# A change to a kernel

A Trainium2 kernel in raw Bass. Each change is traced through the code before it is run; then its result is given, and at the end why.

## The inputs

From the reference program:

~~~python
D_MODEL = 1024
BATCH = 1
SEQ = 256
DEPTH = 2
CHUNK = 64
N_META = 16
Q_BLOCK = 128
PAD = Q_BLOCK - N_META
N_A_LAYERS = DEPTH // 2
N_B_LAYERS = DEPTH - N_A_LAYERS
RMS_EPS = 1e-6
GN_EPS = 1e-5
ROPE_THETA = 10000.0
MASK_VALUE = -1e30
RET_HEADS = 4
RET_QK_DIM = D_MODEL // RET_HEADS
RET_V_DIM = 2 * D_MODEL // RET_HEADS
RET_IN = 2 * RET_HEADS * RET_QK_DIM + 2 * RET_HEADS * RET_V_DIM
MLA_HEADS = 8
MLA_NOPE = 128
MLA_ROPE = 64
MLA_V = 128
MLA_Q_RANK = 768
MLA_KV_RANK = 512
FFN_HIDDEN = ((8 * D_MODEL + 3 * 256 - 1) // (3 * 256)) * 256
DEPTH_2 = 1
H_A = 8
HD_A = 64
W_A = H_A * HD_A
MOBA_BLOCK = 256
MOBA_TOPK = 3
Q_CHUNK = 64
NUM_BUCKETS = 32
MAX_EXACT = NUM_BUCKETS // 2
MAX_DISTANCE = 128
H_B = 4
HD_B = 128
W_B = H_B * HD_B
CONV_K = 4
DN_CHUNK = 64
N_GROUPS = 4
EXPERTS_PER_GROUP = 8
TOPK_IN_GROUP = 2
D_FF_EXPERT = 256
D_IN = 3 * W_A + 4 * W_B + 2 * H_B + 2 * D_MODEL
N_MOD = 6
EPS = 1e-6
NEG = -1e30
_drawn_inputs = setup_inputs
def setup_inputs(seed=0):
    out = dict(first_inputs(seed))
    for name, value in second_inputs(seed + 1).items():
        if name != "x":
            out[name + "_2"] = value
    return out
def setup_inputs(seed=0):
    import zlib
    import numpy as np
    out = dict(_drawn_inputs(seed))
    spreads = {}
    factors = {'norm_mix_g': 3.749,
     'norm_ffn_g': 4.391,
     'ret_gn_g': 8.0,
     'mla_norm_kv_g': 8.0,
     'mla_kv_a_norm_g': 8.0,
     'mla_q_a_norm_g': 8.0,
     'rel_bias_2': 3.152,
     'final_norm_w_2': 7.78,
     'norm1_w_2': 8.0,
     'norm2_w_2': 4.781,
     'b_mod_2': 3.458,
     'onorm_w_2': 8.0,
     'b_rg_2': 8.0,
     'b_re_2': 23.304}
    for name, (base, spread) in spreads.items():
        noise = np.random.default_rng([zlib.crc32(name.encode()), seed]).standard_normal(out[name].shape)
        drawn = base * np.exp(spread * noise) if base else spread * noise
        out[name] = jnp.asarray(drawn.astype(out[name].dtype))
    for name, factor in factors.items():
        out[name] = (out[name] * factor).astype(out[name].dtype)
    return out
~~~

## The kernel

This version passes the check below. Parts that the changes do not touch are left out, as marked.

~~~python
import numpy as np
import concourse.bass as bass
from concourse import mybir
from concourse.alu_op_type import AluOpType as ALU
from contextlib import ExitStack
F32 = mybir.dt.float32
F32R = mybir.dt.float32r
I32 = mybir.dt.int32
ACT = mybir.ActivationFunctionType
AX = mybir.AxisListType
D = 1024
KD = 8
NMETA = 16
NX = 256
NT = NMETA + NX
HID = 2816
KH = HID // 128
TILES = ((0, 16), (16, 144), (144, 272))
# ... lines 19 to 24 left out
def dense_plan():
# ... lines 26 to 43 left out
    for layer in range(2):
# ... lines 45 to 56 left out
        w13 = [(f"w{a}_{layer}", m) for m in range(KH) for a in (1, 3)]
# ... lines 58 to 64 left out
    first = {"z": 24, "g": 28, "q": 0, "k": 4}
    for i, c in enumerate(ORDER):
        if c == "v":
            outer(8, [("w_in", m) for m in range(8, 12)])
        else:
            serial("w_in", 8, [first[c] + ORDER[:i].count(c)])
# ... lines 71 to 87 left out
CST = (("ident", 128), ("ones", 128), ("sel4", 4), ("cos_r", NT), ("sin_r", NT), ("perm", 128), ("cos_m", NT), ("sin_m", NT),
       ("mask", 144 + NT))
NTAB = 128 + 2 * NT + 144 + NT
SC = 192.0 ** -0.5
COFF, NC = offsets(CST)
C3 = (("upper", 128), ("block", 128), ("m_lo", 128), ("m_up", 128), ("lev2", 128), ("lev4", 128), ("lev8", 128),
      ("lev16", 128), ("lev32", 128), ("lev64", 128))
C3OFF, NC3 = offsets(C3)
R6 = {"cb": 36, "v4": 2, "r4": 2, "t4": 2, "L": 72, "gm": 2,
      "ge": 8, "gs": 2, "ohg": 8, "tmp4": 8, "mn": 2, "mn8": 8, "tmp": 64, "sel": 64, "m1": 8, "m2": 8, "oh1": 64,
# ... lines 98 to 105 stand in the diff
STEPS = (1, 1, 1, 1, 2, 1, 1)
class Queue:
    def __init__(self, sem):
        self.sem, self.count, self.items, self.seen, self.clock = sem, 0, [], {}, 0.0
    def wait(self, *after):
        for tok in after:
            if tok is None:
                continue
            if isinstance(tok, list):
                self.wait(*tok)
                continue
# ... lines 117 to 136 left out
def width(ap):
    n = 1
    for k in ap.shape[1:]:
# ... lines 140 to 147 left out
class Ring:
# ... lines 149 to 151 left out
    def load(self, slot, out, in_, *after):
# ... lines 153 to 155 left out
        self.busy[0] = max(self.busy[0], self.queue.clock + 1.0) + width(out) * out.shape[0] * 4 / 360e3
# ... lines 157 to 162 left out
class Program:
    def __init__(self, nc, ctx, io):
# ... lines 165 to 168 left out
        self.bank = [ctx.enter_context(nc.psum_tensor(f"bank{i}", [128, 512], F32)) for i in range(8)]
        self.bank_free = [[] for _ in range(8)]
# ... lines 171 to 175 left out
    def place(self, name, free, at, dtype=F32):
# ... lines 177 to 182 left out
    def columns(self, n):
# ... lines 184 to 186 left out
        return self.col[:, self.col_at - n:self.col_at]
    def now(self):
        return [(q.sem, q.count) for q in (self.pe, self.act, self.dve, self.pool)]
    def mm(self, out, lhsT, rhs, start, stop, *after, last=False):
        f = lambda e: e.matmul(out, lhsT, rhs, start=start, stop=stop)
        n, rows = width(out), out.shape[0]
        if rhs.dtype == F32R:
            cost = max(0.107, n * 0.000425)
        else:
            cost = max(0.213, n * 0.0017) * (1.0 if rows > 64 or n < 256 else 0.52 if rows > 32 else 0.27)
        return self.pe.do(f, *after, cost=cost) if last else self.pe.silent(f, *after, cost=cost)
    def tr(self, out, in_, ident, *after, last=False):
        f = lambda e: e.transpose(out, in_, ident)
        return self.pe.do(f, *after, cost=0.11) if last else self.pe.silent(f, *after, cost=0.11)
    def a(self, out, in_, func, *after, scale=1.0, bias=None, accum=None):
        kw = {"scale": scale}
        if bias is not None:
            kw["bias"] = bias
        if accum is not None:
            kw["accum_out"] = accum
        self.table(func)
        return self.act.do(lambda e: e.activation(out, in_, func, **kw), *after,
                           cost=0.1 + width(out) * 0.00083 + 0.09 * (bias is not None) + 0.09 * (not isinstance(scale, float)))
# ... lines 210 to 217 left out
    def stt(self, q, out, x, s, y, op0, op1, *after):
        return q.do(lambda e: e.scalar_tensor_tensor(out=out, in0=x, scalar=s, in1=y, op0=op0, op1=op1), *after,
                    cost=0.065 + min(width(out), 64) * 0.001 + width(out) * 0.00104)
# ... lines 221 to 229 left out
    def spawn(self, lane, *gens):
        for g in gens:
            self.lanes.setdefault(lane, []).append([g, None])
# ... lines 233 to 258 left out
    def polls(self):
        for _ in range(STEPS[self.phase]):
# ... lines 261 to 266 left out
    def need(self, given, *lanes):
        while not given():
# ... lines 269 to 297 left out
    def raw_halves(self, c):
        for half in range(2):
            w = slice(CW // 2 * half if c + half else CW // 4, CW // 2 * half + CW // 2)
            self.raw_in[c, half] = self.raw_ring.load(c + (NRAW if half else 0), self.raw[c][:, w],
                                                      self.io["ws"][c][:, w])
    def first(self):
        w = slice(0, CW // 4)
        t = self.raw_ring.load(NRAW + 2, self.raw[0][:, w], self.io["ws"][0][:, w])
        def cut():
            u = self.a(self.whi[0][:, w], self.raw[0][:, w], ACT.Copy, t)
            self.lo_done["first"] = self.tt(self.dve, self.wlo[0][:, w], self.raw[0][:, w],
                                            self.whi[0][:, w].bitcast(F32), ALU.subtract, u)
        return cut
    def split_hi(self, c, half):
        if c < self.nchunk:
            free = self.pe_done[c - NHI] if c >= NHI else None
            w = slice(CW // 2 * half if c + half else CW // 4, CW // 2 * half + CW // 2)
            self.hi_done[c, half] = self.a(self.whi[c % NHI][:, w], self.raw[c % NRAW][:, w], ACT.Copy,
                                           self.raw_in[c, half], free)
    def split_lo(self, c, half):
        if c < self.nchunk:
            free = self.pe_done[c - NLO] if c >= NLO else None
            w = slice(CW // 2 * half if c + half else CW // 4, CW // 2 * half + CW // 2)
# ... lines 321 to 323 left out
    def tile(self, bank, n, xhi, xlo, start, stop, *after, last=False):
# ... lines 325 to 328 left out
        ready = self.lo_done[(c, t // 8) if self.tile_at > 3 else "first"]
# ... lines 330 to 332 left out
        last = last or t == CH - 1
# ... lines 334 to 347 left out
    def wide(self, banks, x, done):
        for k in range(len(x)):
# ... lines 350 to 354 left out
            for i, b in enumerate(banks):
                s = slice(128 * i, 128 * i + 128)
                self.until(tok, self.lo_done[c, t // 8])
                self.mm(self.bank[b][:, :], hi[:, s], wh, k == 0, False, tok, self.lo_done[c, t // 8],
                        self.bank_free[b] if k == 0 else None)
                self.mm(self.bank[b][:, :], lo[:, s], wh, False, False)
                got = self.mm(self.bank[b][:, :], hi[:, s], wl, False, end, last=True)
                if end:
                    done(i, b, got)
                self.polls()
            self.advance(4, got)
    def group(self, bank, n, x, done):
        for k in range(len(x)):
            hi, lo, tok = self.wanted(x, k)
            end = k == len(x) - 1
            got = self.tile(bank, n, hi, lo, k == 0, end, self.bank_free[bank] if k == 0 else None, tok, last=end)
            if not end:
                self.polls()
        done(bank, got)
# ... lines 374 to 378 left out
    def groups(self, banks, n, x, done, at=None):
        toks = []
        for k in range(len(x)):
# ... lines 382 to 385 left out
            for b in banks:
                got = self.tile(b, n, hi, lo, k == 0, end, self.bank_free[b] if k == 0 else None, tok, last=end)
# ... lines 388 to 391 left out
        for i, b in enumerate(banks):
            done[i](b, toks[i])
        self.polls()
    def split(self, hi, lo, x, *after, q=None, g=None):
        q = q or self.dve
        if g is None:
            t = self.a(hi, x, ACT.Copy, *after)
            return self.tt(q, lo, x, hi.bitcast(F32), ALU.subtract, t)
        t = self.a(hi, x, ACT.Copy, *after, scale=g)
        return self.stt(self.dve, lo, x, g, hi.bitcast(F32), ALU.mult, ALU.subtract, t)
    def cut(self, parts, k, hi, lo, x, *after, g=None, then=None):
        t = self.a(hi, x, ACT.Copy, *after, scale=1.0 if g is None else g)
        def rest():
# ... lines 405 to 407 left out
            else:
                u = self.stt(self.dve, lo, x, g, hi.bitcast(F32), ALU.mult, ALU.subtract, t)
# ... lines 410 to 412 left out
        self.spawn("lo", rest())
class Norm:
    def __init__(self, p, acc, sq, n, count, eps):
        self.p, self.acc, self.sq, self.n, self.count, self.eps = p, acc, sq, n, count, eps
        self.k, self.last = 0, None
    def add(self, x, *after):
        p, n = self.p, self.n
        if self.k == 0:
            self.last = self.read = p.tt(p.pool, self.acc[:, 0:n], x, x, ALU.mult, *after)
        else:
            s = self.read = p.tt(p.pool, self.sq[:, 0:n], x, x, ALU.mult, *after, self.last)
            self.last = p.tt(p.pool, self.acc[:, 0:n], self.acc[:, 0:n], self.sq[:, 0:n], ALU.add, s)
        self.k += 1
    def fast(self, x, sqs, *after):
        p, n = self.p, self.n
        if self.k == 0:
            self.last = p.tt(p.pool, self.acc[:, 0:n], x, x, ALU.mult, *after)
            self.added = [None, None]
        else:
            i = self.k % 2
            s = p.tt(p.pool, sqs[i][:, 0:n], x, x, ALU.mult, *after, self.added[i])
# ... lines 434 to 440 stand in the diff
        cuts = TILES if n == NT else ((0, 128), (128, 256))
        w = len(cuts)
# ... lines 443 to 450 stand in the diff
        yield x
        y = spread(p, out, bank, r, cuts, x)
        given(done, y, r, x)
def spread(p, out, bank, r, cuts, *after):
    o = p.bank[bank]
    for i, (a, b) in enumerate(cuts):
        t = p.mm(o[:, a:b], r[0:b - a, i:i + 1].to_broadcast([b - a, 128]), p.ident[0:b - a, 0:b - a], True, True,
                 *after, p.bank_free[bank] if i == 0 else None, last=i == len(cuts) - 1)
    t = p.cp(p.dve, out, o[:, 0:cuts[-1][1]], t)
    p.bank_free[bank] = [t]
    return t
def rsqrt(p, out, v, tmp, *after):
# ... lines 463 to 466 left out
    t = p.stt(d, tmp, tmp, -10.0 / 3.0, tmp, ALU.add, ALU.mult, t)
    t = p.stt(d, out, tmp, 5.0, out, ALU.add, ALU.mult, t)
    t = p.tt(d, tmp, out, out, ALU.mult, t)
    t = p.stt(d, tmp, tmp, -27.0 / 1024.0, v, ALU.mult, ALU.mult, t)
    return p.stt(d, out, tmp, 0.5625, out, ALU.add, ALU.mult, t)
def layer0(p):
    io, dve, pool, bank, free = p.io, p.dve, p.pool, p.bank, p.bank_free
    at = p.scratch
    both = []
    for n, size in (("q1", NT), ("q2", NT), ("k1", NT), ("k2", NT)):
        pair = []
        for i in range(2):
            t, at = p.place(f"{n}_{i}", [size], at)
            pair.append(t)
        both.append(pair)
    vraw, at = p.place("vraw", [4, NT], at)
    vtok, at = p.place("vtok", [3, 512], at)
    PT, at = p.place("PT", [NDEC], at)
# ... lines 485 to 493 left out
    for i in range(2):
        t, bt = p.place(f"dec{i}", [NDEC], bt)
# ... lines 496 to 514 left out
    x, R, acc = p.xa, p.R, p.acc
# ... lines 516 to 518 left out
    norm = Norm(p, p.acc, p.sq, NT, D, 1e-6)
    xs = []
    p.first_cut()
    for k in range(KD):
        norm.fast(h[:, k, :], (p.sq, sq), hin[k])
# ... lines 524 to 526 left out
            p.split_hi(k // 4, k // 2 % 2)
            p.split_lo(k // 4, k // 2 % 2)
    p.split_hi(2, 0)
    p.split_hi(2, 1)
    p.raw_load(4)
    p.raw_load(5)
    box0 = {}
    past = {"z": 0, "v": 0}
    def factor(done, rdone, r, tok):
        p.acc_free = done
# ... lines 537 to 543 stand in the diff
    z_done = None
    vt_done = None
    zs = [None] * 16
    attn_q = [None] * 4
    def rope(hd, which, banks, ready):
        y1, y2 = both[2 * which][hd % 2], both[2 * which + 1][hd % 2]
        nonlocal rt_free
        free_y = attn_q[hd - 2] if hd >= 2 else None
        P1, P2 = bank[banks[0]][:, 0:NT], bank[banks[1]][:, 0:NT]
        r = [rt[:, i, :] for i in range(4)]
        a = p.tt(dve, r[0], P1, CR[:, :], ALU.mult, ready[0], box0["C"], rt_free)
        b = p.tt(dve, r[1], P2, SR[:, :], ALU.mult, ready[1], box0["S"])
        c = p.tt(dve, r[2], P1, SR[:, :], ALU.mult)
        d = p.tt(dve, r[3], P2, CR[:, :], ALU.mult)
        free[banks[0]], free[banks[1]] = [c], [d]
        t1 = p.tt(pool, y1[:, :], r[0], r[1], ALU.subtract, a, b, free_y)
        t2 = p.tt(pool, y2[:, :], r[2], r[3], ALU.add, c, d, free_y)
        rt_free = [t1, t2]
        return [t1, t2]
    def attention(hd, box):
        nonlocal o_done, z_done, vt_done
        q = both[0][hd % 2], both[1][hd % 2]
# ... lines 566 to 587 stand in the diff
        if hd + 2 < 4:
            dec_in.append(s_dec.load(hd % 2, dec[hd % 2][:, :], io["dec"][hd + 2], pt[2]))
        for m in range(4):
# ... lines 591 to 604 stand in the diff
        past["v"] = hd + 1
        yield [*vt, *pt]
# ... lines 607 to 618 stand in the diff
            tmv.append(s)
            yield None
        yield tmv
        v = rs[:, 0, :]
        t = p.ts(dve, v, mv[:, :, 1], 1e-5, None, ALU.add, None, tmv, z_done)
        t = rsqrt(p, rs[:, 1, :], v, rs[:, 2, :], t)
        t = p.stt(dve, rs[:, 3, :], mv[:, :, 0], -1.0, rs[:, 1, :], ALU.mult, ALU.mult, t)
        tn = []
        for i, (a, b) in enumerate(TILES):
            u = p.a(on[0:b - a, i, :], bank[ob[i]][0:b - a, :], ACT.Identity, t, z_done,
                    scale=rs[0:b - a, 1, i:i + 1], bias=rs[0:b - a, 3, i:i + 1])
            free[ob[i]] = [u]
            tn.append(u)
        gn = p.g("gn_g")
        for m in range(4):
            yield lambda: None if box["g"][m] is None else [*tn, box["g"][m]]
            bk = (4, 5, 6, 7)[m]
            for i, (a, b) in enumerate(TILES):
                t = p.tr(bank[bk][:, a:b], on[0:b - a, i, 128 * m:128 * m + 128], p.ident[0:b - a, 0:b - a],
                         tn[i], free[bk] if i == 0 else None, last=i == 2)
            f = 4 * hd + m
            z = zt[:, m % 2, :]
            t = p.stt(dve, z, bank[bk][:, 0:NT], gn[:, f:f + 1], sg[:, m, :], ALU.mult, ALU.mult, t,
                      box["g"][m], zs[f - 2][2] if f >= 2 else None)
            free[bk] = [t]
# ... lines 644 to 647 left out
    for hd in range(4):
        box = {"v": [None] * 4, "g": [None] * 4}
# ... lines 650 to 652 left out
        def value(m, b):
            def evac_v(b, tok):
                t = p.a(vraw[:, m, :], bank[b][:, 0:NT], ACT.Copy, tok, vt_done)
# ... lines 656 to 658 left out
        if hd == 0:
# ... lines 660 to 662 left out
            p.need(lambda: "C" in box0, "norm")
# ... lines 664 to 668 left out
        box["qk"] = [tq, rope(hd, 1, (2, 3), (ready[2], ready[3]))]
        if hd == 0:
            p.need(lambda: "Rtok" in box0, "norm")
        p.spawn("attention", attention(hd, box))
# ... lines 673 to 676 left out
        for m in range(4):
            def evac_g(b, tok):
                t = p.tt(dve, gm[:, b % 2, :], bank[b][:, 0:NT], R[:, :], ALU.mult, tok,
# ... lines 680 to 684 left out
    xs, norm = residual(p, zs, NT, 0, [(p.xa, "norm_ffn0", 0)])
    p.drain("lo")
    return xs[0], norm
def residual(p, x, n, c0, nexts):
    norm = Norm(p, p.acc, p.sq, n, D, 1e-6)
    xs = [Parts(KD, "lo") for _ in nexts]
    def evac(m, b, tok):
        hm = p.h[:, m, c0:c0 + n]
        t = p.tt(p.dve, hm, p.bank[b][:, 0:n], hm, ALU.add, tok, p.h_in[m])
        p.bank_free[b] = [t]
        norm.add(hm, t, p.acc_free)
        for i, ((hi, lo), g, skip) in enumerate(nexts):
# ... lines 697 to 702 left out
    return xs, norm
def ffn(p, xs, norm, n, c0, nexts, at):
    dve, pool, bank, free = p.dve, p.pool, p.bank, p.bank_free
# ... lines 706 to 712 left out
    R = p.R[:, 0:n]
    ts = [None] * KH
    box = {}
    prod = [None] * KH
    def evac(m, which, b, tok):
        i = m % 2
        p.need(lambda: "R" in box, "norm")
        if which == 0:
            t = p.tt(dve, m1[:, i, :], bank[b][:, 0:n], R, ALU.mult, tok, box["R"], prod[m - 2] if m > 1 else None)
            free[b] = [t]
            box[m] = p.a(s1[:, i, :], m1[:, i, :], ACT.Silu, t)
        else:
            t = p.tt(dve, m3[:, i, :], bank[b][:, 0:n], R, ALU.mult, tok, prod[m - 2] if m > 1 else None)
# ... lines 726 to 730 left out
    def factor(done, rdone, r, tok):
        p.acc_free, box["R"] = done, rdone
    p.spawn("norm", norm.finish(R, 6, factor, KD))
# ... lines 734 to 736 left out
    p.spawn("mod", mod.slabs())
# ... lines 738 to 755 left out
def layer1(p, xq, xkv, norm):
    io, dve, pool, bank, free = p.io, p.dve, p.pool, p.bank, p.bank_free
# ... lines 758 to 768 left out
    vt, at = p.place("vt", [3, 1024], at)
# ... lines 770 to 776 left out
    pt0, _ = p.place("pt0", [2, NX], p.acc2_at)
# ... lines 778 to 787 left out
    R = p.R
    box = {}
    cs = []
    def factor(name):
        def given(done, rdone, r, tok):
            p.acc_free, box[name], box[name, "col"] = done, rdone, (r, tok)
        return given
    p.spawn("norm", norm.finish(R[:, :], 7, factor("R"), KD))
    norm2 = Norm(p, p.acc, p.sq, NT, 512, 1e-6)
    ckv, cq = Parts(4, "lo"), Parts(6, "lo")
    def evac_kva(m, b, tok):
        i = m % 2
        p.need(lambda: "R" in box, "norm")
        p.need(lambda: m < 2 or ckv[m - 2], "lo")
        t = p.tt(dve, ct[:, i, :], bank[b][:, 0:NT], R[:, :], ALU.mult, tok, box["R"],
                 [ckv[m - 2][2], cs[m - 2]] if m > 1 else None)
        free[b] = [t]
# ... lines 805 to 808 left out
    p.spawn("norm", norm2.finish(R2[:, :], 6, factor("R2"), 4))
# ... lines 810 to 812 left out
        free[b] = [t]
# ... lines 814 to 824 left out
    def evac_kr(b, tok):
        pend["kr"] = rope(kr[:, :], b, NT, 0, R[:, :], tok, tab_in)
# ... lines 827 to 829 left out
    def evac_qa(m, b, tok):
# ... lines 831 to 835 left out
        t = p.tt(dve, ct[:, i, 0:NX], bank[b][:, 0:NX], R[:, NMETA:NT], ALU.mult, tok, x()[2],
                 cs[m + 2] if m < 2 else cs3[m - 2])
        free[b] = [t]
# ... lines 839 to 843 left out
    p.spawn("norm", norm3.finish(R3[:, :], 7, factor("R3"), 6))
# ... lines 845 to 848 left out
    def values():
        for half in range(2):
            for hh in range(4):
                h = 4 * half + hh
                yield lambda: vin.get(h)
                for i, (a, b) in enumerate(TILES):
                    t = p.tr(bank[4 + i][0:b - a, 128 * hh:128 * hh + 128], vr[:, h % 2, a:b], p.ident, vin[h],
                             free[4 + i] if hh == 0 else None, last=i == 2 or hh == 3)
                    if hh == 3:
                        box[f"vt{i}"] = t
                vfree[h % 2] = t
                vcount[0] = h + 1
                if hh == 3:
                    p.need(lambda: ("R2", "col") in box, "norm")
                    for i, (a, b) in enumerate(TILES):
                        u = p.a(vt[0:b - a, i, 512 * half:512 * half + 512], bank[4 + i][0:b - a, :], ACT.Copy,
                                box[f"vt{i}"], box["R2", "col"][1],
                                scale=box["R2", "col"][0][0:b - a, i:i + 1])
                        free[4 + i] = [u]
                        vdone[half, i] = u
    def evac_v(h, b, tok):
# ... lines 870 to 874 left out
        vin[h] = p.a(vr[:, h % 2, :], bank[b][:, 0:NT], ACT.Copy, tok, vfree[h % 2])
        free[b] = [vin[h]]
        if h == 0:
            p.spawn("values", values())
# ... lines 879 to 884 left out
    def attend(h):
# ... lines 886 to 895 left out
        for i, (o, n) in enumerate(((0, 144), (144, 272))):
# ... lines 897 to 899 left out
        free[b] = [tm[1]]
        t = p.ts(dve, mx[:, i2, 2:4], mx[:, i2, 0:2], -SC, None, ALU.mult, None, *tm)
        te = []
        for i, (o, n) in enumerate(((0, 144), (144, 272))):
# ... lines 904 to 908 left out
        for i, (o, n) in enumerate(((0, 144), (144, 272))):
# ... lines 910 to 912 left out
        p.tr(bank[6][:, 0:128], ex[:, i2, 16:144], p.ident, tn[0], free[6])
        p.tr(bank[7][0:16, 0:128], ex[:, i2, 0:16], p.ident, free[7])
        p.tr(bank[6][:, 128:256], ex[:, i2, 160:288], p.ident, tn[1])
        p.tr(bank[6][:, 256:384], ex[:, i2, 288:416], p.ident)
        t = p.tr(bank[7][0:16, 128:256], ex[:, i2, 144:160], p.ident, last=True)
        ptf[i2] = t
        a1 = p.a(pt1[:, i2, :], bank[6][:, 0:384], ACT.Copy, t, box.get(("pv", i2)))
        a0 = p.cp(dve, pt0[0:16, i2, :], bank[7][0:16, 0:NX], t, box.get(("pv", i2)))
        free[6], free[7] = [a1], [a0]
        yield [a0, a1]
        ve = vt[:, :, 128 * h:128 * h + 128]
# ... lines 924 to 928 left out
        u = p.a(oh[:, h, :], sc[:, 0:256], ACT.Copy, t)
        w = p.tt(dve, ol[:, h, :], sc[:, 0:256], oh[:, h, :].bitcast(F32), ALU.subtract, u)
        free[b] = [w]
        os_[h] = (oh[:, h, :], ol[:, h, :], w)
    for pr in range(4):
        b0 = 0
        for e in range(2):
            def evac_kn(b, tok):
                h = 2 * pr + e
                p.need(lambda: "R2" in box, "norm")
# ... lines 939 to 941 left out
        def evac_qr(b, tok):
            p.need(lambda: "R3" in box, "norm")
            pend["qr"] = rope(qr[:, pr, :], b, NX, NMETA, R3[:, :], tok, box["R3"])
# ... lines 945 to 953 left out
        p.spawn("even", attend(2 * pr))
        p.spawn("odd", attend(2 * pr + 1))
    xs, norm = residual(p, os_, NX, NMETA, [(p.xa, "norm_ffn1", 0)])
    p.drain("lo")
    return xs[0], norm
class Modulation:
# ... lines 960 to 967 left out
        self.inn, self.free, self.summed = {}, {}, None
# ... lines 969 to 981 left out
    def slabs(self):
        p = self.p
        bank = p.bank[7]
        while self.step < self.limit:
# ... lines 986 to 990 left out
            for c in (slice(0, 512), slice(512, 1024)):
                if k == 0:
                    t = p.a(w[:, c], w[:, c], ACT.Copy, self.inn[i], self.silu, scale=s)
                else:
                    t = p.stt(p.dve, w[:, c], w[:, c], s, prev[:, c], ALU.mult, ALU.add, self.inn[i], self.silu,
# ... lines 996 to 1002 left out
            if k == 7:
                for q in range(2):
                    o = 64 * (r % 2) + 32 * q
                    t = p.mm(bank[o:o + 32, :], p.ones[:, 0:32], w[:, 512 * q:512 * q + 512], True, True, self.summed,
                             p.bank_free[7], last=q == 1)
                self.free[i] = t
                self.load(i + 4)
                if r % 2:
                    t = p.a(self.out[:, :], bank[:, :], ACT.Copy, t)
# ... lines 1012 to 1015 left out
                    c = slice(8 * r - 8, 8 * r + 8)
# ... lines 1017 to 1019 left out
                    p.bank_free[7] = [t]
# ... lines 1021 to 1026 left out
def bias_table(p, at):
# ... lines 1028 to 1033 left out
    t = p.mm(p.bank[7][0:8, 0:384], rb[0:32, 0:8], rb[0:32, 8:392], True, True, t1, t2, p.bank_free[7], last=True)
    t = p.stt(p.dve, row[0:8, :], p.bank[7][0:8, 0:384], 8.0, rb[0:8, 392:776], ALU.mult, ALU.add, t)
    p.bank_free[7] = [t]
# ... lines 1037 to 1040 left out
def final_residual(p, ts):
    n = NX
    na, nb = Norm(p, p.acc, p.sq, n, D, 1e-6), Norm(p, p.acc2, p.sq2, n, D, 1e-6)
    xs, xd = Parts(KD, "lo"), [None] * KD
    hi, lo = p.xd
    def evac(m, b, tok):
        hm = p.h[:, m, NMETA:NT]
        t = p.tt(p.dve, hm, p.bank[b][:, 0:n], hm, ALU.add, tok)
        p.bank_free[b] = [t]
        na.add(hm, t, p.acc_free)
        read = na.read
# ... lines 1052 to 1061 left out
def modulation_columns(p):
# ... lines 1063 to 1071 left out
    def shift(*after):
        two = m[:, 0:8].unsqueeze(2).to_broadcast([128, 8, 2])
        w = p.a(hi[:, :, NX:NX + 2], two, ACT.Copy, *p.mod_done, *after)
        return p.tt(p.dve, lo[:, :, NX:NX + 2], two, hi[:, :, NX:NX + 2].bitcast(F32), ALU.subtract, w)
    p.shift = shift
def block2(p, xs, xd, na, nb, ex):
    io, dve, pool, bank, free = p.io, p.dve, p.pool, p.bank, p.bank_free
# ... lines 1079 to 1089 left out
    sd, at = p.place("convt", [4, NX], at)
# ... lines 1091 to 1105 left out
    vat, _ = p.place("vat", [2, 512], p.acc2_at)
    sm, ct = p.place("sma", [2, 384], vf_at)
    bias = [p.place("bias0", [NX], ct)[0]]
    pt, ct = p.place("pta", [2, 384], kq_at)
# ... lines 1110 to 1114 left out
    yah, _ = p.place("yah", [4, NX], eg_at, F32R)
    yal, _ = p.place("yal", [4, NX], end_at, F32R)
    oT, _ = p.place("oT", [4, NX], s0)
    oss, _ = p.place("oss", [2, 2, NX], s0 + 4096)
    ybh, _ = p.place("ybh", [4, NX], s0 + 12288, F32R)
    ybl, _ = p.place("ybl", [4, NX], s0 + 8192, F32R)
    bas, _ = p.place("bas", [NX], p.xa_at + 16 * NX * 4)
    gates, _ = p.place("gates", [16, NX], p.xa_at)
# ... lines 1123 to 1133 left out
    box = {}
    R, Rp = rr[:, 0:NX], rr[:, NX:2 * NX]
# ... lines 1136 to 1138 left out
        for i, acc in enumerate((p.acc2, p.acc2, p.acc, p.acc)):
# ... lines 1140 to 1146 left out
        free[7] = [b]
# ... lines 1148 to 1155 left out
        free[7] = [box["R"]]
# ... lines 1157 to 1162 left out
    done = [0]
# ... lines 1164 to 1184 left out
    def evac_conv(kind, i, b, tok, first=False):
# ... lines 1186 to 1209 left out
    tmp, _ = p.place("h1tmp", [4, NX], s0)
# ... lines 1211 to 1213 left out
        after = [xd[k], box.get(("sf", i)), start, box["RR"]]
# ... lines 1215 to 1247 left out
    free[0] = [x]
# ... lines 1249 to 1261 left out
        free[b] = [t["z", i]]
# ... lines 1263 to 1265 left out
        free[b] = [gt[i]]
# ... lines 1267 to 1274 left out
        free[b] = [dn[key]]
    def evac_va(i, b, tok):
        dn["v", i] = p.a(vat[:, i, :], bank[b][:, :], ACT.Copy, tok, p.acc_free, box["R"], start)
        free[b] = [dn["v", i]]
# ... lines 1279 to 1293 left out
        free[b] = [half[i]]
# ... lines 1295 to 1297 left out
        free[b] = [x]
# ... lines 1299 to 1317 left out
def moba(p, e, d, qa, ka, vat, bias, biases, sm, mx, pt, yah, yal, ya, dn):
    dve, bank, free = p.dve, p.bank, p.bank_free
    b, r = 4 + e, slice(64 * e, 64 * e + 64)
    spans = ((0, 128), (128, 256))
    tr = pv = None
# ... lines 1323 to 1332 left out
    for hp in range(4):
# ... lines 1334 to 1343 left out
        free[b] = [tm[1]]
# ... lines 1345 to 1359 left out
        tr = p.tr(bank[b][:, 256:384], sm[:, e, 256:384], p.ident, last=True)
        ev = p.a(pt[:, e, :], bank[b][:, 0:384], ACT.Copy, tr, pv, room)
        free[b] = [ev]
# ... lines 1363 to 1368 left out
        free[b] = [w]
# ... lines 1370 to 1378 left out
class Delta:
# ... lines 1380 to 1386 left out
        dve, pool, bank, free, tk = p.dve, p.pool, p.bank, p.bank_free, m["tk"]
# ... lines 1388 to 1397 left out
        free[7] = [a2]
# ... lines 1399 to 1425 left out
        free[7], free[6] = [x0], [x1]
# ... lines 1427 to 1434 left out
    def normalise(self, which):
        p, m, t = self.p, self.m, self.t
        dve, pool, bank, free = p.dve, p.pool, p.bank, p.bank_free
        kq, ss = m["kq"], m["ss"]
        for pair in range(2):
# ... lines 1440 to 1447 left out
            col, x = self.lengths(b, ss, ds, 1.0, 4e-6)
# ... lines 1449 to 1461 left out
    def lengths(self, b, ss, ds, a, c):
# ... lines 1463 to 1466 left out
        col = p.columns(12)
        x = p.ts(p.dve, col[:, 0:4], p.bank[b][:, 0:4], a, c, ALU.mult, ALU.add, x)
        p.bank_free[b] = [x]
# ... lines 1470 to 1484 left out
        dve, bank, free = p.dve, p.bank, p.bank_free
# ... lines 1486 to 1496 left out
        free[b] = [t["kd", i]]
# ... lines 1498 to 1503 left out
        free[b] = [t["vb", i]]
    def matrices(self, i):
        p, m, t = self.p, self.m, self.t
        dve, pool, bank, free = p.dve, p.pool, p.bank, p.bank_free
# ... lines 1508 to 1511 left out
        PT = m["PTd"]
# ... lines 1513 to 1532 left out
        free[b4] = [b_]
        b_ = p.a(PT[:, i, :, :], PT[:, i, :, :], ACT.Exp, b_)
        a = p.tt(dve, m["N"][:, i, :, :], four(bank[b6][:, :]), DD, ALU.mult, a, y, p.scratch_free)
        free[b6] = [a]
# ... lines 1537 to 1544 left out
        free[b6] = [t["PT", i]]
# ... lines 1546 to 1549 left out
        free[b4] = [z]
# ... lines 1551 to 1553 left out
        dve, pool, bank, free = p.dve, p.pool, p.bank, p.bank_free
# ... lines 1555 to 1564 left out
        free[b4] = [b]
# ... lines 1566 to 1592 left out
        free[b4] = [t["U", i]]
        t["w", i] = p.cp(dve, Bm, four(bank[b6][:, :]), y)
        free[b6] = [t["w", i]]
    def scan(self):
        p, m, t = self.p, self.m, self.t
        dve, pool, bank, free = p.dve, p.pool, p.bank, p.bank_free
        U, wT, vn, kq, PT = m["N"], m["Bm"], m["Tt"], m["kq"], m["PTd"]
# ... lines 1600 to 1640 left out
    def output(self, pr):
        p, m, t = self.p, self.m, self.t
        dve, pool, bank, free = p.dve, p.pool, p.bank, p.bank_free
# ... lines 1644 to 1649 left out
        col, x = self.lengths(b4, s2, [s], 4.0 / 128, 4e-6)
# ... lines 1651 to 1653 left out
        free[b4] = [y]
# ... lines 1655 to 1661 left out
        free[b] = [d]
def router_in(p):
    p.wr, _ = p.place("wr6", [288], p.rv_at)
    p.c6, _ = p.place("c6", [200], p.xa_at + 16384)
# ... lines 1666 to 1670 left out
class Experts:
# ... lines 1672 to 1682 left out
        self.xr, _ = p.place("xr6", [4, NX], p.acc2_at)
# ... lines 1684 to 1704 left out
        self.xs, _ = p.place("xs6", [1024], A)
        self.yg, _ = p.place("yg6", [1024], A)
# ... lines 1707 to 1733 left out
    def project(self, ms):
        p = self.p
        io, dve, pool, bank, free = p.io, p.dve, p.pool, p.bank, p.bank_free
# ... lines 1737 to 1744 left out
        norm = Norm(p, p.acc, p.sq, NX, D, 1e-6)
        tr = {}
# ... lines 1747 to 1772 left out
        free[7] = [self.cb]
        p.groups([0, 1, 2, 3], NX, ms, [lambda b, tok, m=m: evac(m, b, tok) for m in range(4)])
        gone = p.now()
        for _ in range(2):
# ... lines 1777 to 1786 left out
        self.norm = norm
        while self.load(("up", "out"), *p.now()[:3], norm.last):
            if self.next >= len(self.slots):
                break
    def route(self):
        p, v = self.p, self.v
        dve, pool, bank, free = p.dve, p.pool, p.bank, p.bank_free
# ... lines 1794 to 1797 left out
        for t in range(2):
            a = p.mm(bank[4][:, t:t + 1], p.acc[:, 128 * t:128 * t + 128], p.ones[:, 0:1], True, True,
                     self.norm.last, free[4] if t == 0 else None, last=t == 1)
        a = p.ts(dve, v("v4"), bank[4][:, 0:2], 1.0 / D, 1e-6, ALU.mult, ALU.add, a)
        free[4] = [a]
        a = r4 = rsqrt(p, v("r4"), v("v4"), v("t4"), a)
        r = [v("r4")[:, t:t + 1] for t in range(2)]
        h0 = p.a(self.hi[:, 0, :], self.x2tok[:, 0, :], ACT.Copy, a, self.tok, scale=r[0])
        x1 = p.a(self.xs[:, :], self.x2tok[:, 1, :], ACT.Copy, scale=r[1])
        h1 = p.a(self.hi[:, 1, :], self.xs[:, :], ACT.Copy, x1)
        l1 = p.tt(pool, self.lo[:, 1, :], self.xs[:, :], self.hi[:, 1, :].bitcast(F32), ALU.subtract, h1)
        for k in range(KD):
            b = k // 4
            x = p.mm(bank[b][:, 128 * (k % 4):128 * (k % 4) + 128],
                     p.modc[:, 40 + k:41 + k].to_broadcast([128, 128]), p.ident, True, True,
                     free[b] if k % 4 == 0 else None, last=k % 4 == 3)
            if k % 4 == 3:
                self.g2 = p.a(self.g2r[:, 512 * b:512 * b + 512], bank[b][:, :], ACT.Copy, x)
                free[b] = [self.g2]
        lg = s2("L", 36)
        for t in range(2):
            a = p.stt(dve, lg[:, t, :], bank[6 + t][:, 0:36], v("r4")[:, t:t + 1], v("cb"), ALU.mult, ALU.add, a,
# ... lines 1820 to 1828 left out
        def groups():
# ... lines 1830 to 1833 left out
            b = p.stt(dve, s2("tmp4", 4), s2("tmp4", 4), -100.0, iota4, ALU.mult, ALU.add, b, self.c_in)
# ... lines 1835 to 1839 left out
        def first(oh, x, mx, a):
# ... lines 1841 to 1844 left out
            t = p.stt(dve, flat("tmp"), flat("tmp"), -100.0, iota8, ALU.mult, ALU.add, t, self.c_in)
# ... lines 1846 to 1849 left out
        oh1 = first("oh1", le, "m1", a)
        next(side, None)
        x = p.stt(dve, wide("sel"), wide("oh1"), -3e38, le, ALU.mult, ALU.add, oh1)
        m2 = first("oh2", wide("sel"), "m2", x)
# ... lines 1854 to 1859 left out
        x = p.mm(bank[4][:, 32:64], p.ones, M[:, 0:32], False, True, last=True)
        p.mm(bank[5][:, 0:32], p.ones, M[:, 0:32], True, False, free[5])
        y = p.mm(bank[5][:, 0:32], p.ones, M[:, 32:64], False, True, last=True)
        a = p.ts(dve, v("pos"), M, -1000.0, 1000.0, ALU.mult, ALU.add, tM)
        l0 = p.stt(dve, self.lo[:, 0, :], self.x2tok[:, 0, :], r[0], self.hi[:, 0, :].bitcast(F32), ALU.mult,
                   ALU.subtract, h0)
        self.pos = p.tt(dve, v("pos"), v("pos"), bank[4][:, 0:64], ALU.add, a, x)
        free[4] = [self.pos]
# ... lines 1868 to 1888 left out
    def run(self):
        p, v = self.p, self.v
        dve, pool, bank, free = p.dve, p.pool, p.bank, p.bank_free
# ... lines 1892 to 1932 left out
        def turned(pr):
            i = pr % 2
            b = self.turn()
            for t in range(2):
                x = p.tr(bank[b][:, 128 * t:128 * t + 128], self.SW[:, i, t, :], p.ident, sw[pr],
                         free[b] if t == 0 else None, last=t == 1)
            reader["SW", i] = x
            a = p.a(self.sg[:, i, :], bank[b][:, 0:256], ACT.Copy, x, adone.get(("a", pr - 2)),
# ... lines 1941 to 1946 left out
        def up(pr):
            q, i = pr // 2, pr % 2
            b = self.turn()
            for k in range(KD):
# ... lines 1951 to 1964 left out
            a = p.stt(dve, self.a_[:, i, :], bank[b][:, 256:512], v("wcol")[:, i:i + 1], self.sg[:, i, :], ALU.mult,
# ... lines 1966 to 1968 left out
        def turn_a(pr):
            i = pr % 2
            b = self.turn()
            for f in range(2):
                x = p.tr(bank[b][:, 128 * f:128 * f + 128], self.a_[:, i, 128 * f:128 * f + 128], p.ident,
                         adone[pr], free[b] if f == 0 else None, last=f == 1)
            reader["a", i] = x
            y = p.a(self.aT[:, i, :], bank[b][:, 0:256], ACT.Copy, x, reader.get(("aT", i)))
            free[b] = [y]
            adone[pr] = y
        def down(pr):
            i = pr % 2
            bs = [self.turn(), self.turn()]
            for half in range(2):
# ... lines 1983 to 1993 left out
                s = slice(512 * half, 512 * half + 512)
                if pr == 15:
# ... lines 1996 to 1999 left out
                    continue
                h = p.a(self.yh[:, s], bank[bs[half]][:, :], ACT.Copy, x, reader.get(("y", half)))
# ... lines 2002 to 2005 left out
        def scatter(pr, halves=(0, 1)):
            i = pr % 2
            for half in halves:
                for t in range(2):
                    o = bank[2 * t + half][:, :]
                    c = self.C[:, i, 128 * t:128 * t + 128]
                    s = slice(512 * half, 512 * half + 512)
# ... lines 2013 to 2018 left out
        def partial():
            for half in range(2):
                for t in range(2):
                    s = slice(512 * half, 512 * half + 512)
# ... lines 2023 to 2071 left out
    def rest(self):
# ... lines 2073 to 2078 left out
        kept = [list(f) for f in p.bank_free]
# ... lines 2080 to 2082 left out
        p.bank_free[:] = kept
# ... lines 2084 to 2088 left out
    def dense(self, ends, loads):
        p, v = self.p, self.v
        dve, pool, bank, free = p.dve, p.pool, p.bank, p.bank_free
        w = [s[0] for s in self.slots]
        h2, xs, wq = w[6], w[7], v("L")[:, 0:64]
        a = p.stt(dve, wq, v("pos"), 64.0, v("W"), ALU.is_ge, ALU.mult, *ends)
        for t in range(2):
            x = p.a(xs[:, 1024 * t:1024 * t + 1024], self.x2tok[:, t, :], ACT.Copy, *ends, scale=v("r4")[:, t:t + 1])
        for k in range(KD):
            for t in range(2):
                y = p.tr(bank[4][:, 128 * t:128 * t + 128], xs[:, 1024 * t + 128 * k:1024 * t + 128 * k + 128],
                         p.ident, x, *ends, a, last=t == 1)
# ... lines 2101 to 2103 left out
        last = ends
        for pr in range(16):
            got = [ring.load(j, w[j][:, :], p.io["we"][6 * pr + j], *last, *loads) for j in range(6)]
            for e in range(2):
                for t in range(2):
                    for k in range(KD):
# ... lines 2110 to 2114 left out
                    a = p.stt(dve, self.a_[:, 0, :], bank[4][:, 256:512], wq[:, c:c + 1], self.sg[:, 0, :],
                              ALU.mult, ALU.mult, s)
                    for f in range(2):
                        x = p.tr(bank[5][:, 128 * f:128 * f + 128], self.a_[:, 0, 128 * f:128 * f + 128], p.ident, a,
                                 last=f == 1)
                    x = p.a(self.aT[:, 0, :], bank[5][:, 0:256], ACT.Copy, x)
# ... lines 2121 to 2127 left out
        for b in range(4):
            t, half = divmod(b, 2)
            s = slice(512 * half, 512 * half + 512)
# ... lines 2131 to 2138 left out
    def tail(self, ydone, c_done):
        p, v = self.p, self.v
        io, dve, pool, bank, free = p.io, p.dve, p.pool, p.bank, p.bank_free
        x3, ys, fw = self.x3, self.ys, self.fw
        sq, xf = [], {}
        for half in range(2):
            s = slice(512 * half, 512 * half + 512)
# ... lines 2146 to 2156 left out
        s = slice(512, 1024)
# ... lines 2158 to 2161 left out
        for t, half, how in ((0, 0, "act"), (1, 0, "dve"), (0, 1, "act"), (1, 1, "stt")):
            s = slice(512 * half, 512 * half + 512)
            r = v("r4")[:, t:t + 1]
            if how == "stt":
                b = p.stt(dve, ys[:, t, s], x3[:, t, s], r, fw[:, s], ALU.mult, ALU.mult, a, xf[t, half], sq)
            elif how == "dve":
                b = p.ts(dve, ys[:, t, s], x3[:, t, s], r, None, ALU.mult, None, a, xf[t, half], sq)
            else:
                b = p.a(ys[:, t, s], x3[:, t, s], ACT.Copy, a, xf[t, half], sq, scale=r)
            p.outs.append(Ring(p.sp, [p.sem(f"s_out{2 * t + half}")]).load(
                0, io["y"][128 * t:128 * t + 128, s], ys[:, t, s], b))
def program(nc, io, dump=None):
    with ExitStack() as ctx:
        p = Program(nc, ctx, io)
        at = p.stream_init(SB0, io["ws"].shape[0])
        p.h, at = p.place("h", [KD, NT], at)
        pairs = []
        for name in ("xa", "xb"):
            pairs.append([])
            p.xa_at, p.xb_at = (at, 0) if name == "xa" else (p.xa_at, at)
            for part in ("hi", "lo"):
                t, at = p.place(name + part, [KD, NT], at, F32R)
# ... lines 2184 to 2186 left out
        for part in ("hi", "lo"):
            t, dt = p.place("xd" + part, [KD, NX + 2], dt, F32R)
# ... lines 2189 to 2198 left out
        p.R, at = p.place("R", [NT], at)
        p.rv_at = at
        at += 288 * 4
        p.col, at = p.place("col", [48], at)
        p.col_at = 0
        p.acc_at = at
        p.acc, at = p.place("acc", [NT], at)
        p.sq, at = p.place("sq", [NT], at)
        p.ident, p.ones, p.sel4 = cst[:, 0:128], cst[:, 128:256], cst[:, 256:260]
# ... lines 2208 to 2213 left out
        x = p.fill(p.dve, p.col[:, 0:1], 0.0)
        p.a(p.col[:, 1:2], p.col[:, 0:1], ACT.Copy, x)
        p.first_cut = p.first()
# ... lines 2217 to 2223 left out
        xs, norm = layer0(p)
        p.scratch_free = p.now()
        p.phase = 1
        p.spawn("mod", bias_table(p, p.xb_at))
        p.mod = Modulation(p, SB1 // 32 * 32 - 2 * CW * 4 - 2048)
        p.mod.start(0)
        xs, norm = ffn(p, xs, norm, NT, 0, [(p.xa, "norm_mix1", NMETA), (p.xb, "norm_kv", 0)], p.scratch)
# ... lines 2231 to 2233 left out
        xs, norm = layer1(p, xs[0], xs[1], norm)
# ... lines 2235 to 2238 left out
        xs, xd, na, nb = ffn(p, xs, norm, NX, NMETA, None, p.scratch)
# ... lines 2240 to 2251 left out
        def _(e):
            p.sp.run(e)
        @block.tensor
        def _(e):
            p.pe.run(e)
        @block.scalar
        def _(e):
            p.act.run(e)
        @block.vector
        def _(e):
            p.dve.run(e)
        @block.gpsimd
        def _(e):
# ... lines 2265 to 2270 left out
def constants():
    c = np.zeros((128, NC), np.float32)
    c[:, COFF["ident"]:COFF["ident"] + 128] = np.eye(128)
    c[:, COFF["ones"]:COFF["ones"] + 128] = 1.0
# ... lines 2275 to 2283 left out
    c[:, COFF["sin_m"]:COFF["sin_m"] + NT] = sin[k % 32] * np.where(k % 64 < 32, -1, 1)[:, None]
    m = COFF["mask"]
    c[0:64, m + 80:m + 144] = -1e30
    c[0:64, m + 144 + 208:m + 144 + 272] = -1e30
    return c
def decay():
    out = np.zeros((4, 128, NDEC), np.float32)
    slot = np.arange(NT) + 112
    chunk = slot // 64
# ... lines 2293 to 2301 stand in the diff
    k, i = np.arange(128)[:, None], np.arange(128)[None, :]
    same = k // 64 == i // 64
    c[:, C3OFF["upper"]:][:, :128] = same & (k <= i)
    c[:, C3OFF["block"]:][:, :128] = same
    c[:, C3OFF["m_lo"]:][:, :128] = np.where(same & (k > i), 0, -1e30)
    c[:, C3OFF["m_up"]:][:, :128] = np.where(same & (k <= i), 0, -1e30)
    for b in (2, 4, 8, 16, 32, 64):
        c[:, C3OFF[f"lev{b}"]:][:, :128] = (k // b == i // b) & (k % b >= b // 2) & (i % b < b // 2)
    return c
# ... lines 2311 to 2322 left out
def pack_stream(mats, plan):
    n = -(-len(plan) // CH)
    ws = np.empty((n, 128, CW), np.float32)
    for i, (mat, k, m) in enumerate(plan):
# ... lines 2327 to 2343 left out
def layout(i):
# ... lines 2345 to 2355 left out
    for a in range(2):
        for n in "123":
            mats[f"w{n}_{a}"] = i["ffn_w" + n][a]
# ... lines 2359 to 2365 left out
    rows = {"dtb": i["dt_bias_2"][0], "alog": i["a_log_2"][0],
            "b_r": np.concatenate([i["b_rg_2"][0], i["b_re_2"][0]])}
    vec = np.empty((128, NV), np.float32)
    for n, k in VEC:
        vec[:, VOFF[n]:VOFF[n] + k] = cols(v[n]) if n in v else np.broadcast_to(rows[n], (128, k))
    tokens = np.concatenate([i["meta"], i["x"][0]])
# ... lines 2372 to 2383 left out
def kernel(**inputs):
# ... lines 2385 to 2388 left out
    io = {n: nc.dram_tensor(n, a.shape, F32, kind="ExternalInput").ap() for n, a in arrays.items()}
# ... lines 2390 to 2394 left out
~~~

## The check

Each version is built for the chip and then run in the instruction-level simulator with its race detector on. The run must end, and the outputs must be finite and agree with the reference within bounds. A version can fail by a data race, a semaphore race, a deadlock, NaN or inf, wrong values, a read of memory that it has not written, or a refusal by the build. The simulator fills memory that was never written with NaN and refuses most reads of bytes that still belong to an earlier tile.

## Change 1, to the kernel above

~~~diff
--- before.py
+++ after.py
@@ -98,8 +98,8 @@
       "oh2": 64, "e2": 8, "msub": 64, "w1": 8, "M": 64, "W": 64, "pos": 64, "wcol": 2, "ssum": 4}
 R6OFF, RTW = offsets(tuple(R6.items()))
 RTW += 2
-DEC = (0, 272, 528)
-NDEC = 656
+DEC = (0, 128, 384)
+NDEC = 512
 WHEN = {}
 TABLES = {ACT.Exp: (0,), ACT.Ln: (5,), ACT.Silu: (18,), ACT.Tanh: (0, 18)}
 SLACK = (0.6, 0.6, 0.6, 1.0, 0.4, 1.0, 0.6)
@@ -434,7 +434,7 @@
             self.last = self.added[i] = p.tt(p.dve, self.acc[:, 0:n], self.acc[:, 0:n], sqs[i][:, 0:n], ALU.add, s,
                                              self.last)
         self.k += 1
-    def finish(self, out, bank, given, tiles):
+    def finish(self, out, bank, given, tiles, meta=False):
         p, n = self.p, self.n
         yield lambda: [self.last, p.cst_in] if self.k == tiles else None
         p.pe.wait(p.cst_in)
@@ -443,8 +443,11 @@
         c = p.columns(3 * w)
         v, t, r = c[:, 0:w], c[:, w:2 * w], c[:, 2 * w:3 * w]
         for i, (a, b) in enumerate(cuts):
-            done = p.mm(p.bank[bank][:, i:i + 1], self.acc[:, a:a + 128], p.ones[:, 0:1], True, True, self.last,
-                        p.bank_free[bank] if i == 0 else None, last=i == w - 1)
+            few = meta and b - a == NMETA
+            for s in range(4 if few else 1):
+                o = p.bank[bank][32 * s:32 * s + 32, i:i + 1] if few else p.bank[bank][:, i:i + 1]
+                done = p.mm(o, self.acc[:, a:a + o.shape[0]], p.ones[:, 0:1], True, True, self.last,
+                            p.bank_free[bank] if i + s == 0 else None, last=i == w - 1)
         x = p.ts(p.dve, v, p.bank[bank][:, 0:w], 1.0 / self.count, self.eps, ALU.mult, ALU.add, done)
         p.bank_free[bank] = [x]
         x = rsqrt(p, r, v, t, x)
@@ -537,7 +540,7 @@
         box0["Rtok"], box0["r"] = tok, r
         box0["C"] = p.tt(dve, CR[:, :], cosr[:, 0, :], R[:, :], ALU.mult, rdone, cos_in)
         box0["S"] = p.tt(dve, SR[:, :], cosr[:, 1, :], R[:, :], ALU.mult, rdone)
-    p.spawn("norm", norm.finish(R[:, :], 6, factor, KD))
+    p.spawn("norm", norm.finish(R[:, :], 6, factor, KD, meta=True))
     tv = p.fill(pool, mv[:, :, :], 1.0)
     o_done = None
     rt_free = None
@@ -566,22 +569,28 @@
         k = both[2][hd % 2], both[3][hd % 2]
         dc = dec[hd % 2]
         yield box["qk"]
-        spots = ((4, 0, 0, 272), (5, 0, 16, 272), (5, 256, 144, 272))
+        spots = ((4, 0, 0, 128), (5, 0, 16, 272), (5, 256, 144, 272))
+        rows = (96, 128, 128)
         sd = []
         for j, (a, b) in enumerate(TILES):
             bk, col, i0, i1 = spots[j]
-            out = bank[bk][0:b - a, col:col + i1 - i0]
             for d in range(2):
-                t = p.mm(out, k[d][:, a:b], q[d][:, i0:i1], d == 0, d == 1, box["qk"],
-                         free[bk] if col == 0 else None, last=d == 1)
+                if j:
+                    t = p.mm(bank[bk][:, col:col + i1 - i0], k[d][:, a:b], q[d][:, i0:i1], d == 0, d == 1, box["qk"],
+                             free[bk] if col == 0 else None, last=d == 1)
+                    continue
+                for i, (c, _) in enumerate(TILES):
+                    t = p.mm(bank[bk][32 * i:32 * i + 32, 0:128], k[d][:, 0:32], q[d][:, c:c + 128], d == 0, d == 1,
+                             box["qk"], free[bk], last=d == 1 and i == 2)
             sd.append(t)
         attn_q[hd] = t
         pt = []
         for j, (a, b) in enumerate(TILES):
             bk, col, i0, i1 = spots[j]
             w = i1 - i0
-            t = p.stt(dve, PT[0:b - a, DEC[j]:DEC[j] + w], bank[bk][0:b - a, col:col + w], box0["r"][0:b - a, j:j + 1],
-                      dc[0:b - a, DEC[j]:DEC[j] + w], ALU.mult, ALU.mult, sd[0] if j == 0 else sd[2], box0["Rtok"],
+            n = rows[j]
+            t = p.stt(dve, PT[0:n, DEC[j]:DEC[j] + w], bank[bk][0:n, col:col + w], box0["r"][0:n, j:j + 1],
+                      dc[0:n, DEC[j]:DEC[j] + w], ALU.mult, ALU.mult, sd[0] if j == 0 else sd[2], box0["Rtok"],
                       dec_in[hd], o_done)
             pt.append(t)
         free[4], free[5] = [pt[0]], [pt[1], pt[2]]
@@ -591,14 +600,18 @@
             yield lambda: box["v"][m]
             for j, (a, b) in enumerate(TILES):
                 bk = (6, 7, 4)[j]
-                t = p.tr(bank[bk][0:b - a, 128 * m:128 * m + 128], vraw[:, m, a:b], p.ident, box["v"][m],
-                         free[bk] if m == 0 else None, last=m == 3)
+                if j:
+                    t = p.tr(bank[bk][:, 128 * m:128 * m + 128], vraw[:, m, a:b], p.ident, box["v"][m],
+                             free[bk] if m == 0 else None, last=m == 3)
+                for i in range(0 if j else 3):
+                    t = p.mm(bank[bk][32 * i:32 * i + 32, 128 * m:128 * m + 128], vraw[:, m, 0:32], p.ident, True,
+                             True, box["v"][m], free[bk] if m == 0 else None, last=m == 3 and i == 2)
                 if m == 3:
                     sd[j] = t
         vt = []
         for j, (a, b) in enumerate(TILES):
             bk = (6, 7, 4)[j]
-            t = p.a(vtok[0:b - a, j, :], bank[bk][0:b - a, :], ACT.Copy, sd[j], o_done)
+            t = p.a(vtok[0:rows[j], j, :], bank[bk][0:rows[j], :], ACT.Copy, sd[j], o_done)
             free[bk] = [t]
             vt.append(t)
         vt_done = sd[2]
@@ -607,12 +620,18 @@
         ob = (5, 6, 7)
         tmv = []
         for i, (a, b) in enumerate(TILES):
-            bk = ob[i]
-            for j in range(i + 1):
+            bk, r = ob[i], slice(32 * i, 32 * i + NMETA)
+            t = p.mm(bank[bk][0:b - a, :], PT[r, 0:b - a], vtok[r, 0, :], True, i == 0, free[bk], vt[0], pt[0],
+                     last=i == 0)
+            if i == 0:
+                first = t
+        for i, (a, b) in enumerate(TILES):
+            bk, t = ob[i], first
+            for j in range(1, i + 1):
                 ja, jb = TILES[j]
                 col = DEC[j] + a - spots[j][2]
-                t = p.mm(bank[bk][0:b - a, :], PT[0:jb - ja, col:col + b - a], vtok[0:jb - ja, j, :], j == 0, j == i,
-                         free[bk] if j == 0 else None, vt[j], pt[j], last=j == i)
+                t = p.mm(bank[bk][0:b - a, :], PT[0:jb - ja, col:col + b - a], vtok[0:jb - ja, j, :], False, j == i,
+                         vt[j], pt[j], last=j == i)
             o_done = t
             s = p.dve.do(lambda e, o=st[0:b - a, i, :], x=bank[bk][0:b - a, :]: e.bn_stats(o, x), t, cost=0.7)
             s = p.dve.do(lambda e, o=mv[0:b - a, i, :], x=st[0:b - a, i, :]: e.bn_aggr(o, x), s, tv)
@@ -2293,9 +2312,10 @@
     for h in range(4):
         log_g = np.log1p(-np.float32(2.0) ** np.float32(-5 - h)).astype(np.float64)
         d = np.exp(log_g * np.abs(slot[None, :] - slot[:, None])) * (chunk[:, None] <= chunk[None, :]) / 16
-        for j, (a, b) in enumerate(TILES):
-            i0 = (0, 16, 144)[j]
-            out[h, :b - a, DEC[j]:DEC[j] + NT - i0] = d[a:b, i0:]
+        for i, (a, b) in enumerate(TILES):
+            out[h, 32 * i:32 * i + NMETA, 0:b - a] = d[0:NMETA, a:b]
+            if i:
+                out[h, :b - a, DEC[i]:DEC[i] + NT - a] = d[a:b, a:]
     return out
 def constants3():
     c = np.zeros((128, NC3), np.float32)
~~~

### Trace

1. The diff, in order.
 - `DEC`/`NDEC`: (0,272,528)/656 become (0,128,384)/512. This resizes `PT`, `dec0`, `dec1` and the `dec` DRAM tensor.
 - `Norm.finish`: gains `meta`. The 16-token column is computed by four 32-row matmuls into the finish bank, column 0.
 - `layer0`: spawns that norm with `meta=True` on bank 6.
 - Scores: meta keys go to bank 4 as three 32-row blocks of 128 columns. `rows = (96, 128, 128)` governs the `PT` write.
 - Values: tokens 0..31 are written three times into bank 6, and `vtok[0:96, 0, :]` is filled.
 - Output: meta products for tiles 0, 1, 2 are issued first into banks 5, 6, 7 from rows 0, 32, 64. The rest accumulate afterwards.
 - `decay()`: writes the matching layout.

2. Table sizes. Block 0 is 128 columns, block 1 is 272-16 = 256, block 2 is 272-144 = 128, so the offsets are 0, 128, 384 and the end is 512 = `NDEC`. `PT` and both `dec` buffers shrink by 576 bytes, a multiple of 32. `decay()` writes `out[h, 32*i:32*i+16, 0:b-a] = d[0:NMETA, a:b]`: i=0 gives rows 0..15, columns 0..15; i=1 rows 32..47, columns 0..127; i=2 rows 64..79, columns 0..127. The others write `d[a:b, a:]`, of 128x256 and 128x128. Does this overlap? Column ranges 0..127, 128..383 and 384..511 are disjoint. Everything else stays `np.zeros`. `dec[hd % 2][:, :]` and `io["dec"][hd + 2]` are both 512 wide. Closed.

3. `finish` with `meta=True`. `cuts` is `TILES` when n is 272. For i=0, `few` holds and s=0..3 writes `bank[6][32*s:32*s+32, 0:1]` with `acc[:, 0:32]` against `ones[:, 0:1]`, giving [32,1]. For i=1, 2 `o.shape[0]` is 128, so `acc[:, 16:144]` and `acc[:, 144:272]` are as before. Are all 128 rows of column 0 written before `p.ts` reads them? Four quadrants of 32, yes. Can one start flag harm another? The Trainium skill's PSUM page says a first matmul clears bits by bank and quadrant and never data; nothing accumulates here. `i + s == 0` waits for the bank once, and only i=2 signals, after in-order matmul completion. Output starts 0, 32, 64, 96 with 32 columns also occur in `Modulation.slabs` (`o = 64 * (r % 2) + 32 * q`), so the operands are legal column tiles. `r[32*s + t, 0]` is now the factor of token t for t below 32. `spread` reads only `r[0:16, 0]`, unchanged in meaning.

4. Scores, j=0. For d=0, i=0..2 the writes are `bank[4][0:32]`, `[32:64]`, `[64:96]`, columns 0..127, with `k[d][:, 0:32]` and `q[d][:, c:c+128]`, c = 0, 16, 144; the last ends at 272. For d=1 the same three accumulate. Three groups are open in one bank: does the second `start` wipe the first group's bits? They sit in different quadrants, and the zero region is bank by quadrant, so no. The signal is on d=1, i=2, the last matmul, so `sd[0]` covers all six. j=1 and j=2 keep bank 5 columns 0..255 and 256..383; the j=1 group is complete before j=2 starts. Closed.

5. `PT` for j=0: rows 0..95, columns 0..127, from bank 4, `box0["r"][0:96, 0:1]` and `dc[0:96, 0:128]`. Any unwritten bytes? Bank 4 rows 0..95 were all written in step 4; r in step 3; dc by DMA under `dec_in[hd]`. Rows 16..31 of each block use real tokens 16..31, finite, times zero. In rows 0..15 columns 16..127 hold finite scores times zero. No NaN enters. j=1, 2 are the former accesses at new offsets, and the write waits on `o_done`, as before.

6. Values. For each m, j=0 issues three matmuls, `vraw[:, m, 0:32]` transposed against the full identity, into `bank[6][32*i:32*i+32, 128*m:+128]`. The result is value rows for tokens 0..31. Each is start and stop, so later m clears only bits. `free[6]` is waited for at m=0; the signal comes at m=3, i=2, and `sd[0]` takes that token. `vtok[0:96, 0, :]` copies exactly the written rows. `vraw[:, m, :]` is written whole by `evac_v` before `box["v"][m]`. Closed.

7. Output, first loop. i=0: `PT[0:16, 0:16]`, `vtok[0:16, 0, :]` to `bank[5][0:16]`, start and stop. i=1: `PT[32:48, 0:128]`, `vtok[32:48, 0, :]` to bank 6. i=2: `PT[64:80, 0:128]`, `vtok[64:80, 0, :]` to bank 7. Both operands start on the same partition, 0, 32 or 64, which the TensorE page allows as row positions. Row block i of `PT` holds keys 0..15 against queries of tile i with that tile's decay, and `vtok` holds the same keys there. `free[6]` is the `vt[0]` copy, `free[7]` the `vt[1]` copy, `free[5]` is `pt[1], pt[2]`; all waited for.

8. Output, second loop. i=0 has no j; it uses `first`, whose matmul signals. i=1: col = 128+16-16 = 128. i=2: j=1 col = 128+144-16 = 256; j=2 col = 384. All match step 2. `start=False` adds to bits set on all four quadrants and 512 columns by the first loop, nothing between clears them. Last `o_done` is tile 2's final matmul; matmuls complete in order, so it covers every `PT` and `vtok` read.

9. Could the meta matmuls from row tiles 32 and 64 collide with the full-height ones in the same bank? The three row-tiled matmuls are in three different banks, so concurrent row tiles never share one. The next write to bank 6 is a K=128 matmul that occupies all row groups, including 32..63, and needs the array that the small one used. The PSUM page's collision is measured between different row tiles of one tiling mode; a full-height matmul is not another tile of that mode. The Trainium skill does not spell out the mixed case, so a small doubt remains about the detector.

10. Banks 6 and 7 are now held open across the `yield None` after tile 0. May another lane take them? Already all three output banks stay occupied across `yield tmv` with stale `free` lists, so another user would break there too; the norm lane's bank 6 use ends before `box["Rtok"]` is available. Main-loop bank lists are left out, so this rests on printed lines: rope uses 0..3.

11. Weighing. Indices, decay layout, quadrants, written rows and signals all agree. The riskiest new access is the full-height accumulation onto row-tiled partial sums in banks 6 and 7; distinct banks `ob = (5, 6, 7)` in the first loop keep the row tiles apart, and PE order covers the rest. The forecast is a pass, with a PSUM conflict the leading alternative.

Verdict before the run: it passes the check (chance of passing: 80 in 100).

### Result

The version passed the check.

## Why change 1 passed

A near version read memory that it had not written, or went out of bounds:

~~~text
RuntimeError: Attempt to read data for psum tensor bank6 (id: 7) accessed memory that's partially uninitialized
~~~

From that version to this one:

~~~diff
--- before.py
+++ after.py
@@ -445,5 +445,5 @@
         for i, (a, b) in enumerate(cuts):
             few = meta and b - a == NMETA
-            for s in range(3 if few else 1):
+            for s in range(4 if few else 1):
                 o = p.bank[bank][32 * s:32 * s + 32, i:i + 1] if few else p.bank[bank][:, i:i + 1]
                 done = p.mm(o, self.acc[:, a:a + o.shape[0]], p.ones[:, 0:1], True, True, self.last,
~~~

The place where the near version broke is the reduced meta column of `finish`. With `meta=True` the 16-token column is no longer one 128-row matmul. It is built from 32-row pieces `p.bank[bank][32 * s:32 * s + 32, i:i + 1]`, while the next read is still `p.ts(p.dve, v, p.bank[bank][:, 0:w], ...)`, all 128 partitions of three columns. `for s in range(4 if few else 1)` makes the pieces cover rows 0 to 127.

With `range(3 if few else 1)` rows 96 to 127 of column 0 are not written by this `finish` before the full-height read, which meets them. The message names `bank6` as "partially uninitialized"; `norm.finish(R[:, :], 6, factor, KD, meta=True)` puts this norm in bank 6. The message does not name the reading instruction, but the only line that differs is that loop bound, so the `p.ts` read is the likely one. The attention itself needs only rows 0 to 95 of the factor (`rows = (96, 128, 128)`); the fourth piece serves the read, not the result.

The rule, that a PSUM read must cover only written bytes, comes from the message. Elsewhere the changed reads cover exactly what was written: bank 4 and bank 6 rows 0 to 95, through `0:n` and `0:rows[j]`.

On a chip. No chip run of this version is shown, and a pass in the simulator leaves that open.

The trace in hindsight. The forecast was right. Step 3 decided it: it asked whether all 128 rows of column 0 are written before `p.ts` and closed this with four pieces of 32, the very line that the near version changes. Step 10 says of banks 6 and 7 "now held open across the `yield None` after tile 0". Bank 5 is held so as well from its first matmul, but that was already so before the change; the words about 6 and 7 stand. No step's argument is false; step 10 only misnames `box0["Rtok"]` as `box["Rtok"]`. Step 9 rested partly on a guess about mixed-height matmuls, and step 10 on main-loop bank lists that are left out. The run settles both for the simulator only. Step 11 ranked the accumulation in banks 6 and 7 as riskiest; the near version broke in `finish` instead.

To carry over. When a full-height matmul into PSUM is split into partition blocks, check that the blocks cover every partition that the next reader's slice names, even rows whose values are never used.
